# A change to a kernel

A Trainium2 kernel in Tile. Each change is traced through the code before it is run; then its result is given, and at the end why.

## The inputs

From the reference program:

~~~python
D_MODEL = 1024
BATCH = 1
SEQ = 512
DEPTH = 2
D_FF = 2816
MLSTM_HEADS = 4
MLSTM_HEAD_DIM = 64
MLSTM_WIDTH = MLSTM_HEADS * MLSTM_HEAD_DIM
MLSTM_CHUNK = 64
SSM_HEADS = 8
SSM_HEAD_DIM = 64
SSM_WIDTH = SSM_HEADS * SSM_HEAD_DIM
SSM_STATE = 128
SSM_GROUPS = 2
SSM_CONV = 4
SSM_CONV_DIM = SSM_WIDTH + 2 * SSM_GROUPS * SSM_STATE
SSM_CHUNK = 128
DIFF_HEADS = 4
DIFF_QK_DIM = 32
DIFF_V_DIM = 64
DIFF_WIDTH = DIFF_HEADS * DIFF_V_DIM
Q_BLOCK = 128
REL_BUCKETS = 32
REL_MAX_DIST = 128
D_MIX = MLSTM_WIDTH + SSM_WIDTH + DIFF_WIDTH
IN_SPLIT_SIZES = (MLSTM_WIDTH, MLSTM_WIDTH, MLSTM_WIDTH, MLSTM_WIDTH, MLSTM_HEADS, MLSTM_HEADS,
                  SSM_WIDTH, SSM_CONV_DIM, SSM_HEADS,
                  2 * DIFF_HEADS * DIFF_QK_DIM, 2 * DIFF_HEADS * DIFF_QK_DIM, DIFF_WIDTH)
D_IN = sum(IN_SPLIT_SIZES)
NORM_EPS = 1e-6
DEPTH_2 = 1
GRID_W = 64
CTX_LEN = 256
MIX_WIDTH = D_MODEL
DN_WIDTH = MIX_WIDTH // 2
DN_HEADS = 4
DN_HEAD_DIM = DN_WIDTH // DN_HEADS
def setup_inputs(seed=0):
    out = dict(first_inputs(seed))
    for name, value in second_inputs(seed + 1).items():
        if name != "x":
            out[name + "_2"] = value
    return out
def setup_inputs(seed=0):
    import zlib
    import numpy as np
    out = dict(_drawn_inputs(seed))
    spreads = {}
    factors = {'ssm_conv_b': 5.277,
     'ctx_2': 6.973,
     'c_ctx_2': 8.0,
     'b_mod_2': 8.0,
     'norm1_2': 8.0,
     'norm2_2': 8.0,
     'a_log_2': 3.73,
     'dn_norm_2': 8.0,
     'pool_scale_2': 4.297,
     'norm_f_2': 2.827}
    for name, (base, spread) in spreads.items():
        noise = np.random.default_rng([zlib.crc32(name.encode()), seed]).standard_normal(out[name].shape)
        drawn = base * np.exp(spread * noise) if base else spread * noise
        out[name] = __import__('jax').numpy.asarray(drawn.astype(out[name].dtype))
    for name, factor in factors.items():
        out[name] = (out[name] * factor).astype(out[name].dtype)
    return out
~~~

## The kernel

This version passes the check below. Parts that the changes do not touch are left out, as marked.

~~~python
import math
from contextlib import ExitStack
import numpy as np
import concourse.bacc as bacc
import concourse.bass as bass
import concourse.tile as tile
from concourse import mybir
from concourse.bass_utils import run_bass_kernel_spmd
F32 = mybir.dt.float32
F32R = mybir.dt.float32r
I32 = mybir.dt.int32
AF = mybir.ActivationFunctionType
OP = mybir.AluOpType
# ... lines 14 to 16 left out
S = 512
# ... lines 18 to 24 left out
def f32(t):
    return t.bitcast(F32)
def split(g, hi, lo, src):
    g.nc.scalar.copy(hi, src)
    g.nc.vector.tensor_sub(lo, src, f32(hi))
def load_w(g, src, cols, n=128, k=None):
    kt = src.shape[0] // 128
    k = k or kt
    raw = g.wraw.tile([128, 8 * WC], F32, name="wraw")[:, :kt * cols].rearrange("p (k c) -> p k c", c=cols)
    g.nc.sync.dma_start(raw, src.rearrange("(k p) c -> p k c", p=128))
    parts = []
    for k0 in range(0, kt, k):
        for c0 in range(0, cols, n):
            hi = g.wsp.tile([128, 4 * WC], F32R, name="whi")[:, :k * n].rearrange("p (k c) -> p k c", c=n)
# ... lines 39 to 42 left out
def mm3(g, out, lhs, rhs, k_list, pump=None):
# ... lines 44 to 57 left out
    nc.vector.tensor_scalar(i, x.bitcast(I32), 1, None, op0=OP.logical_shift_right)
# ... lines 59 to 69 left out
def row_stats(g, sqs, nt, pool):
# ... lines 71 to 81 left out
    pb = sm(g)
# ... lines 83 to 91 left out
def scaled_x(g, w, more=None):
# ... lines 93 to 96 left out
    sums = []
# ... lines 98 to 109 left out
def ffn(g, norm_w, w_gate, w_up, w_down, side, groups, steps, more=None):
# ... lines 111 to 113 left out
    for nch in groups:
        hs = []
        for c in range(c0, c0 + nch):
            wg = load_w(g, w_gate[:, c * 256:(c + 1) * 256], 256)
            wu = load_w(g, w_up[:, c * 256:(c + 1) * 256], 256)
            for m in range(2):
# ... lines 120 to 125 left out
                pu = fm_proj(g, xh, xl, wu[m])
# ... lines 127 to 145 left out
def bc(ap, shape):
    return ap.to_broadcast(shape)
# ... lines 148 to 181 left out
def fm_proj(g, xh, xl, w, c0=0, ks=range(NK), k0=0, pump=None):
    p = g.ps_m.tile([128, 512], F32, name="mm")
    wh, wl = w
    cs = slice(c0, c0 + 128)
# ... lines 186 to 202 left out
def sm(g):
    return g.ps_s.tile([128, 512], F32, name="sm")
def mixer(g, L, w_in, w_out):
    nc, M = g.nc, g.mix
    V = g.V[L]
    xh, xl, rt, rb = scaled_x(g, V["mix_norm"])
    load_rows(g, L)
    g.scr = lambda: M.tile([128, S + 4], F32, name="scr", bufs=14)
# ... lines 211 to 252 left out
    def scale_qk():
        pt = sm(g)
# ... lines 255 to 259 left out
        for t in (2, 3, 0, 1):
# ... lines 261 to 264 left out
            parts = [g.scr()[:, :S].bitcast(F32R) for _ in range(2)]
# ... lines 266 to 275 left out
    def gates():
# ... lines 277 to 286 left out
        pc = sm(g)
# ... lines 288 to 293 left out
        cs = M.tile([128, 80], F32, name="cs")
# ... lines 295 to 392 left out
def ssd(g, V, fm, G, ys):
# ... lines 394 to 399 left out
    def product(todo):
# ... lines 401 to 403 left out
        py = sm(g)
# ... lines 405 to 416 left out
        if c0 < NT - 1:
# ... lines 418 to 422 left out
            if c0:
                nc.vector.tensor_mul(h8(new), h8(prev), bc(etot[:, c0, :, None], [128, 8, 64]))
                nc.vector.tensor_add(new, new, pst)
            else:
                nc.scalar.copy(new, pst)
            prev = new
    for c in range(NT):
        ts = slice(c * 128, (c + 1) * 128)
        px = sm(g)
        for t in range(4):
            nc.tensor.transpose(px[:, t * 128:(t + 1) * 128], fm[t][:, ts], g.ident)
        xc = h8(g.scr()[:, :S])
        nc.vector.tensor_mul(xc, h8(px), bc(spl[:, c, 0:8][:, :, None], [128, 8, 64]))
        nc.vector.tensor_mul(h8(ysd[c]), h8(px), bc(V["D"][:, :, None], [128, 8, 64]))
        bt = xcd = None
        if c < NT - 1:
            pb = sm(g)
            for q in range(2):
                nc.tensor.transpose(pb[:, q * 128:(q + 1) * 128], fm[4 + q][:, ts], g.ident)
            bt = g.scr()[:, :256].rearrange("p (a b) -> p a b", a=2)
            nc.scalar.copy(bt, pb[:, 0:256].rearrange("p (a b) -> p a b", a=2))
            xcd = h8(g.scr()[:, :S])
            nc.gpsimd.tensor_mul(xcd, xc, bc(dec_in[:, c, :, None], [128, 8, 64]))
# ... lines 446 to 449 left out
        cb = g.scr()[:, :256].rearrange("p (a b) -> p a b", a=2)
        nc.scalar.copy(cb, pcb[:, 0:256].rearrange("p (a b) -> p a b", a=2))
        es = []
        for q in range(2):
            pa = sm(g)
            e = g.scr()[:, :S].rearrange("p (h d) -> p h d", h=4)
            for h in range(4):
                hh = 4 * q + h
                nc.tensor.matmul(pa[:, h * 128:(h + 1) * 128], bc(dtA[:, c, hh:hh + 1], [128, 128]), g.triu,
                                 start=True, stop=True)
                nc.vector.scalar_tensor_tensor(e[:, h, :], pa[:, h * 128:(h + 1) * 128], acs[:, c, hh:hh + 1], g.mneg,
                                               op0=OP.subtract, op1=OP.min)
            nc.scalar.activation(e, e, AF.Exp)
            nc.vector.tensor_mul(e, e, bc(cb[:, q:q + 1, :], [128, 4, 128]))
# ... lines 464 to 472 left out
    while G.get("z") != 2:
        yield
    ssq = M.tile([128, NT, 2], F32, name="ssq")
    sq = g.scr()[:, :256]
# ... lines 477 to 484 left out
    for c in range(NT):
        for q in range(2):
            y = ys[1 + q][:, c, :]
            nc.vector.scalar_tensor_tensor(y, y, srn[:, c, q:q + 1], V["snorm"][:, q * 256:(q + 1) * 256],
# ... lines 489 to 491 left out
def mlstm(g, gt, G, qk, vx, ycat):
# ... lines 493 to 496 left out
    pt = sm(g)
    for i in range(NT):
        nc.tensor.transpose(pt[0:4, i * 128:(i + 1) * 128], a[:, i, :], g.ident)
    aT = g.scr()[0:4, :S]
    nc.vector.tensor_copy(aT, pt[0:4, :])
# ... lines 502 to 505 left out
    for i in range(NT):
        nc.tensor.transpose(pg[:, 4 * i:4 * i + 4], Gr[:, i * 128:(i + 1) * 128], g.ident[0:4, 0:4])
# ... lines 508 to 513 left out
    def product(h, P):
        pn = sm(g)
        for i in range(NT):
            for j in range(i + 1):
                nc.tensor.matmul(pn[:, 66 * i:66 * i + 66], P[j][:, (i - j) * 128:(i - j + 1) * 128], vx[:, j, h, :],
                                 start=(j == 0), stop=(j == i))
        nc.scalar.copy(num[:, h], pn[:, 0:264].rearrange("p (c d) -> p c d", d=66))
        nsq = g.scr()[:, :256].rearrange("p (c d) -> p c d", d=64)
# ... lines 522 to 524 left out
    for h in range(4):
        pr = slice(64 * (h % 2), 64 * (h % 2) + 64)
        pG = sm(g)
        nc.tensor.matmul(pG, bc(g.ident[0:4, h:h + 1], [4, 128]), Gr, start=True, stop=True)
        P = []
        for j in range(NT):
            W = S - 128 * j
            d = g.scr()[:, :W]
            js = slice(j * 128, (j + 1) * 128)
# ... lines 534 to 536 left out
            if W > 128:
                nc.scalar.activation(d[:, 128:], pG[:, 128 * (j + 1):], AF.Exp, scale=-1.0, bias=a[:, j, h:h + 1])
            pq = sm(g)
            nc.tensor.matmul(pq[:, :W], qk[1, h // 2][pr, js], qk[0, h // 2][pr, j * 128:], start=True, stop=True)
            nc.vector.tensor_mul(d, d, pq[:, :W])
# ... lines 542 to 562 left out
    for h in range(4):
        nc.vector.tensor_mul(num[:, h, :, 0:64], num[:, h, :, 0:64], bc(mrn[:, h, :, None], [128, NT, 64]))
        y = ycat[:, :, h * 64:(h + 1) * 64]
        nc.gpsimd.tensor_mul(y, y, num[:, h, :, 0:64])
def attention(g, V, ks, qkd, dv, ycat):
# ... lines 568 to 573 left out
    def load_q(m):
        for r, i in enumerate((0, 0, 1)):
            src = qkd[i, m % 2, :, (m // 2) * 128:(m // 2 + 1) * 128].rearrange("(g p) t -> p g t", p=32)
            nc.sync.dma_start(f32(qt)[32 * r:32 * r + 32, m % 2], src)
# ... lines 578 to 580 left out
    for n in range(len(units) + 3):
        if n >= 3:
# ... lines 583 to 585 left out
            aT = aTs.pop(n - 3)
# ... lines 587 to 589 left out
            if h == 3:
                o = ycat[:, i, :]
                nc.scalar.copy(o, po[:, 0:256])
                sq = g.scr()[:, :256]
                nc.scalar.activation(sq, o, AF.Square)
                nc.vector.reduce_sum(oss[:, i, :], sq.rearrange("p (h d) -> p h d", h=4), axis=AX.X)
        if 2 <= n < len(units) + 2:
            i, h = units[n - 2]
            W = 128 * (i + 1)
            pr = prs.pop(n - 2)
            pT = sm(g)
            for j in range(i + 1):
                nc.tensor.transpose(pT[:, j * 128:(j + 1) * 128], pr[:, j * 128:(j + 1) * 128], g.ident)
            aT = g.scr()[:, :S]
            nc.scalar.copy(aT[:, 0:W], pT[:, 0:W])
            aTs[n - 2] = aT
        if n < len(units):
# ... lines 607 to 609 left out
            W = 128 * (i + 1)
            pr = [g.scr()[:, 0:W] for _ in range(2)]
            mx = M.tile([128, 2], F32, name="amx", bufs=2)
            su = M.tile([128, 2], F32, name="asu", bufs=2)
            for e in range(2):
                p = sm(g)
                nc.tensor.matmul(p[:, :W], qt[0:96, h // 2, 2 * (h % 2) + e], ks[2 * h + e][0:96, 0:W],
                                 start=True, stop=True)
                nc.vector.tensor_tensor_reduce(pr[e], p[:, :W], g.bias[:, h, S - W:], 1.0, -3e38,
# ... lines 619 to 624 left out
            nc.vector.tensor_scalar(pr[1], pr[1], su[:, 1:2], V["nlam"], op0=OP.mult, op1=OP.mult)
# ... lines 626 to 632 left out
    for i in range(NT):
        o = ycat[:, i, :].rearrange("p (h d) -> p h d", h=4)
        nc.vector.tensor_mul(o, o, bc(orn[:, i, :, None], [128, 4, 64]))
        nc.gpsimd.tensor_mul(o, o, bc(V["subln"][:, None, :], [128, 4, 64]))
def modulation(g, I):
    nc, P = g.nc, g.sd
# ... lines 639 to 645 left out
    nc.vector.tensor_add(fold, g.ident[:, 0:32], g.ident[:, 32:64])
    nc.vector.tensor_add(fold, fold, g.ident[:, 64:96])
    nc.vector.tensor_add(fold, fold, g.ident[:, 96:128])
    for b in range(3):
        accs = [P.tile([128, 2048], F32, name=f"macc{i}") for i in range(2 if b == 0 else 1)]
        for k in range(NK):
            w = P.tile([128, 2048], F32, name="mw", bufs=2)
            nc.sync.dma_start(w, I["w_mod"][k * 128:(k + 1) * 128, b * 2048:(b + 1) * 2048])
            for i, acc in enumerate(accs):
# ... lines 655 to 660 left out
        for i, acc in enumerate(accs):
# ... lines 662 to 669 left out
            dst = g.modc if i else g.mod[:, 16 * b:16 * b + 16]
            nc.vector.tensor_add(dst, p[:, 0:16], v["b_mod"][:, 16 * b:16 * b + 16])
def norm_mod(g, xs, n, norm, shift, scale, hi, lo, pool, ring):
    nc = g.nc
    nt = n // 128
# ... lines 675 to 681 left out
    rt, rb = row_stats(g, (acc, sq), nt, pool)
# ... lines 683 to 700 left out
def delta_gates(g, ab, nt, pool, pre):
    nc = g.nc
    def t(n):
        return pool.tile([128, nt, 8], F32, name=pre + n, bufs=1)
    r = {}
    u, la = t("gu"), t("la")
    nc.vector.tensor_add(u, ab[:, :, 0:8], bc(g.V2["dt_bias"][:, None, :], [128, nt, 8]))
    softplus(g, la, u, pool)
    nc.vector.tensor_mul(la, la, bc(g.V2["negA"][:, None, :], [128, nt, 8]))
    nc.vector.tensor_scalar(la, la, -127.0, None, op0=OP.max)
    be = t("be")
    nc.scalar.activation(be, ab[:, :, 8:16], AF.Exp, scale=-1.0)
    nc.vector.tensor_scalar(be, be, 1.0, None, op0=OP.add)
    nc.vector.reciprocal(be, be)
    a, rest = t("a"), t("rest")
# ... lines 716 to 725 stand in the diff
        for d, tri in ((0, g.triu), (1, g.tril)):
            nc.tensor.matmul(pv[:, 0, i, :, 4 * d:4 * d + 4], tri, src[:, :, 4 * d:4 * d + 4], start=True, stop=True)
# ... lines 728 to 733 stand in the diff
    nc.vector.tensor_add(ex[:, 1], sums[:, 0, 0], sums[:, 0, 1])
    nc.vector.tensor_add(ex[:, 2], sums[:, 1, 0], sums[:, 1, 1])
    nc.vector.tensor_sub(ex[:, 3], sums[:, 0, 1], sums[:, 1, 1])
    nc.scalar.activation(ex, ex, AF.Exp)
    r["etot"], r["eg"] = ex[:, 2], ex[:, 0]
    r["neg_eg"], r["beta"], r["nbeta"], r["btail"] = t("neg"), t("bex"), t("nbe"), t("bt")
    nc.vector.tensor_scalar(r["neg_eg"], ex[:, 0], -1.0, None, op0=OP.mult)
# ... lines 741 to 743 left out
    r["tri"], r["id"] = g.tri_r, g.id_r
    return r
def hv(t):
    return t.rearrange("p (h d) -> p h d", h=4)
CS = 8 * (16 * 128 + 16)
def matrices(t):
    return bass.AP(tensor=t.tensor, offset=t.offset, ap=[[128, 128], [CS, 8], [1, 128]])
def prep_keys(g, kraw, nt, P, kt, kf):
    nc = g.nc
    pq = sm(g)
    for h in range(4):
        sq = P["scr"]()[:, :nt * 128]
        nc.scalar.activation(sq, kraw[h], AF.Square)
        for c in range(nt):
            nc.tensor.matmul(pq[:, 4 * c + h:4 * c + h + 1], sq[:, c * 128:(c + 1) * 128], g.ones[:, 0:1],
                             start=True, stop=True)
    st = P["pool"].tile([128, nt, 4], F32, name=P["pre"] + "kst")
    nc.vector.tensor_scalar(st, pq[:, 0:4 * nt].rearrange("p (c h) -> p c h", h=4), 1e-6, None, op0=OP.add)
    rn = P["pool"].tile([128, nt, 4], F32, name=P["pre"] + "krn")
    rsqrt(g, rn, st, P["pool"], P["pre"] + "k")
    yield
    for c in range(nt):
        p = sm(g)
        for h in range(4):
            nc.tensor.transpose(p[:, h * 128:(h + 1) * 128], kraw[h][:, c * 128:(c + 1) * 128], g.ident)
        nc.vector.tensor_mul(hv(kt[c]), hv(p), bc(rn[:, c, :, None], [128, 4, 128]))
        yield
    for c in range(nt):
        p = sm(g)
        for h in range(4):
            nc.tensor.transpose(p[:, h * 128:(h + 1) * 128], kt[c][:, h * 128:(h + 1) * 128], g.ident)
        nc.scalar.copy(kf[c], p)
        yield
def turn_values(g, vraw, nt, vt):
    for c in range(nt):
        p = sm(g)
        for h in range(4):
            g.nc.tensor.transpose(p[:, h * 128:(h + 1) * 128], vraw[h][:, c * 128:(c + 1) * 128], g.ident)
        g.nc.scalar.copy(vt[c], p)
        yield
def delta_round(g, cs, kf, gates, P, out, q=None):
    nc, pool = g.nc, P["pool"]
# ... lines 786 to 809 stand in the diff
        yield
    scr = g.dscr[g.dn % 2]
    g.dn += 1
    nc.sync.dma_start(matrices(scr[0]), Q)
    if q is not None:
        while len(q) < 4:
# ... lines 816 to 826 stand in the diff
    out["b"] = True
    D = pool.tile([64, 16, 16], F32, name="dl_D", bufs=1)
    X = pool.tile([64, 16, 16], F32, name="dl_X", bufs=P["xb"])
    XT = pool.tile([64, 16, 16], F32, name="dl_XT", bufs=P["xb"])
    def blocks(t, m0):
        a = scr[t]
        return bass.AP(tensor=a.tensor, offset=a.offset + m0 * CS, ap=[[CS // 8, 32], [128, 16], [1, 16]])
    nc.sync.dma_start(D[0:32], blocks(0, 0))
    nc.sync.dma_start(XT[32:64], blocks(0, 4))
    nc.vector.tensor_copy(D[32:64], XT[32:64].rearrange("p a b -> p b a"))
    nc.gpsimd.tensor_copy(X.rearrange("p a b -> p (a b)"), g.eye16[0:64, :])
    yield
    for i in range(1, 16):
        t = P["scr"]()[0:64, :256]
        tv = t[:, :i * i].rearrange("p (a b) -> p a b", b=i)
        nc.vector.tensor_mul(tv, X[:, 0:i, 0:i].rearrange("p j c -> p c j"), bc(D[:, 0:i, i][:, None, :], [64, i, i]))
        nc.vector.reduce_sum(X[:, i, 0:i], tv, axis=AX.X)
        if i % 4 == 3:
            yield
    nc.vector.tensor_copy(XT, X.rearrange("p a b -> p b a"))
    for t, m0, src in ((1, 0, X), (2, 4, X), (2, 0, XT), (1, 4, XT)):
        nc.sync.dma_start(blocks(t, m0), src[8 * m0:8 * m0 + 32])
# ... lines 849 to 881 stand in the diff
    U, at = res["u"], res.get("at")
    def four(lhs, rhs):
        p = sm(g)
        for h in range(4):
            hs = slice(h * 128, (h + 1) * 128)
            nc.tensor.matmul(p[:, hs], lhs(h, hs), rhs(h, hs), start=True, stop=True)
        return p
    def scaled(dst, p, col, add):
        for h in range(4):
            hs = slice(h * 128, (h + 1) * 128)
            nc.vector.scalar_tensor_tensor(dst[:, hs], p[:, hs], col(h), add[:, hs], op0=OP.mult, op1=OP.add)
    x, u, ud = {}, {}, {}
    for d, c in enumerate(cs):
        if st[d] is None:
            x[d] = vt[c]
            continue
        x[d] = P["scr"]()[:, :S]
        p = four(lambda h, hs: kf[c][:, hs], lambda h, hs: st[d][:, hs])
        scaled(x[d], p, lambda h: gates["neg_eg"][:, c, 4 * d + h:4 * d + h + 1], vt[c])
    yield
    for d, c in enumerate(cs):
        p = four(lambda h, hs: U[:, 4 * d + h, :], lambda h, hs: x[d][:, hs])
        if not last:
            ud[d] = P["scr"]()[:, :S]
            nc.vector.tensor_mul(hv(ud[d]), hv(p), bc(gates["btail"][:, c, 4 * d:4 * d + 4][:, :, None], [128, 4, 128]))
        if q is not None:
            u[d] = P["scr"]()[:, :S]
            nc.scalar.copy(u[d], p)
    yield
    old = list(st)
    if not last:
        for d, c in enumerate(cs):
            p = four(lambda h, hs: kt[c][:, hs], lambda h, hs: ud[d][:, hs])
            n = P["s"](d)
            if st[d] is None:
                nc.scalar.copy(n, p)
            else:
                scaled(n, st[d], lambda h: gates["etot"][:, c, 4 * d + h:4 * d + h + 1], p)
            st[d] = n
        yield
    if q is not None:
        for d, c in enumerate(cs):
            p = four(lambda h, hs: at[:, 4 * d + h, :], lambda h, hs: u[d][:, hs])
# ... lines 925 to 928 left out
            p = four(lambda h, hs: q[h][:, c * 128:(c + 1) * 128], lambda h, hs: old[d][:, hs])
            scaled(o_acc[c], p, lambda h: gates["eg"][:, c, 4 * d + h:4 * d + h + 1], o_acc[c])
            yield
def delta_ab(g, xh, xl, n, pool, pre, ring):
    nc = g.nc
    nt = n // 128
# ... lines 935 to 938 left out
    nc.scalar.copy(t, p[0:16, :n])
    yield
    p = sm(g)
    for i in range(nt):
        nc.tensor.transpose(p[:, 16 * i:16 * i + 16], t[:, i * 128:(i + 1) * 128], g.ident[0:16, 0:16])
    ab = pool.tile([128, nt, 16], F32, name=pre + "ab")
    nc.vector.tensor_copy(ab, p[:, 0:16 * nt].rearrange("p (c h) -> p c h", h=16))
    return ab
def context(g, I):
    nc, P = g.nc, g.sd
# ... lines 949 to 960 left out
    gates = delta_gates(g, ab, 2, P, "c_")
# ... lines 962 to 971 left out
    kt, kf, vt = [[P.tile([128, S], F32, name="c_" + nm, bufs=2) for _ in range(2)] for nm in ("kt", "kf", "vt")]
    mem = dict(scr=ring, pool=P, pre="c_", xb=1, free=lambda: True)
    yield from prep_keys(g, raw[0:4], 2, mem, kt, kf)
# ... lines 975 to 977 left out
    for r in range(2):
# ... lines 979 to 982 left out
        yield from delta_round(g, (r, 1 - r), kf, gates, mem, res)
        yield from delta_scan(g, (r, 1 - r), st, kt, kf, vt, res, gates, mem)
    g.st = st
def token_mixer(g, I):
    nc, P = g.nc, g.dp
    v = g.V2
    rows = P.tile([128, 128], F32, name="t_rows")
    r0 = I["vecr2"]
    nc.scalar.dma_start(rows, bass.AP(tensor=r0.tensor, offset=r0.offset + 16, ap=[[0, 128], [1, 128]]))
# ... lines 992 to 1003 left out
    mem = dict(scr=ring, pool=P, pre="t_", xb=1)
# ... lines 1005 to 1021 left out
            next(ab)
    except StopIteration as s:
        ab = s.value
    gates = delta_gates(g, ab, NT, P, "t_")
    kt, kf, vt = [[P.tile([128, S], F32, name="t_" + nm, bufs=4) for _ in range(NT)] for nm in ("kt", "kf", "vt")]
    qs = []
    st = list(g.st)
    o_acc = {}
# ... lines 1030 to 1036 stand in the diff
        m = dict(mem, e=lambda: place[0], q=lambda: place[1 + r % 2], t=lambda: place[3], w=lambda: place[4],
                 free=lambda: r == 0 or "u" in res[r - 1])
        yield from delta_round(g, chunks[r], kf, gates, m, res[r], qs)
    def scan(r):
        while "u" not in res[r] or not vt_done:
            yield
        for c in chunks[r]:
            if c not in o_acc:
                o_acc[c] = P.tile([128, S], F32, name="t_raw", bufs=4)
        yield from delta_scan(g, chunks[r], st, kt, kf, vt, res[r], gates, mem, o_acc, qs, first=r < 2,
                              last=r == NT - 1)
    def recurrence():
        rounds, scans = [], [scan(r) for r in range(NT)]
        started = 0
        while scans:
# ... lines 1052 to 1054 left out
            for gens in (rounds, scans):
                for gen in gens[:2 if gens is rounds else 1]:
                    if next(gen, gens) is gens:
# ... lines 1058 to 1060 left out
    side.add(prep_keys(g, raw, NT, mem, kt, kf))
# ... lines 1062 to 1079 left out
    for c in range(2):
        uh, ul = [b4(F32R).rearrange("p (i c) -> p i c", i=NT) for _ in range(2)]
        ps = tok_proj(g, xh, xl, load_w(g, w_in[:, 528 + c * 256:784 + c * 256], 256, 256, 4), 256)
        for i, p in enumerate(ps):
            split(g, uh[:, i, :], ul[:, i, :], p[:, :256])
            side.pump(2)
        for q in (2 * c, 2 * c + 1):
            box = []
            raw_b = g.wraw.tile([128, 8 * WC], F32, name="wraw")[:, :2048].rearrange("p (k c) -> p k c", c=S)
            nc.sync.dma_start(raw_b, I["box"][q].rearrange("(k p) t -> p k t", p=128))
            for h in range(2):
                b = g.wsp.tile([128, 4 * WC], F32R, name="whi")[:, :1024].rearrange("p (k c) -> p k c", c=S)
                nc.scalar.copy(b, raw_b[:, 2 * h:2 * h + 2, :])
                box += [b[:, 0, :], b[:, 1, :]]
            p = g.ps_m.tile([128, 512], F32, name="mm")
            us = slice((q % 2) * 128, (q % 2 + 1) * 128)
# ... lines 1096 to 1103 left out
            pw = P.tile([128, 128], F32, name="t_pw")
# ... lines 1105 to 1110 left out
    for c in range(2):
        ps = tok_proj(g, xh, xl, load_w(g, w_in[:, 16 + c * 256:272 + c * 256], 256, 256, 4), 256)
        for i, p in enumerate(ps):
# ... lines 1114 to 1121 left out
    for c in range(NT):
        sq = ring()
        nc.scalar.activation(sq, o_acc[c], AF.Square)
        nc.vector.reduce_sum(oss[:, c, :], hv(sq), axis=AX.X)
# ... lines 1126 to 1128 left out
    for c in range(NT):
        for h in range(4):
            hs = slice(h * 128, (h + 1) * 128)
            nc.vector.scalar_tensor_tensor(o_acc[c][:, hs], o_acc[c][:, hs], orn[:, c, h:h + 1], rows,
# ... lines 1133 to 1136 left out
    for k in range(4):
        split(g, yh[:, 4 + k, :], yl[:, 4 + k, :], yp[:, k, :])
    for k in range(4):
        p = sm(g)
        for i in range(NT):
            nc.tensor.transpose(p[:, i * 128:(i + 1) * 128], o_acc[i][:, k * 128:(k + 1) * 128], g.ident)
        split(g, yh[:, k, :], yl[:, k, :], p)
# ... lines 1144 to 1158 left out
def route(g, raw, rt, cst, P, aff, place):
    nc = g.nc
    mx = P.tile([128, NT], F32, name="r_mx")
    nc.vector.tensor_mul(aff, raw.rearrange("p (i e) -> p i e", e=16), bc(rt[:, :, None], [128, NT, 16]))
    nc.vector.tensor_add(aff, aff, bc(cst[:, None, :], [128, NT, 16]))
    nc.vector.reduce_max(mx, aff, axis=AX.X)
    nc.vector.tensor_sub(aff, aff, bc(mx[:, :, None], [128, NT, 16]))
# ... lines 1166 to 1168 left out
    nc.vector.tensor_mul(aff, aff, bc(mx[:, :, None], [128, NT, 16]))
    p = sm(g)
    for i in range(NT):
        nc.tensor.transpose(p[0:16, i * 128:(i + 1) * 128], aff[:, i, :], g.ident)
# ... lines 1173 to 1182 left out
    nc.vector.tensor_tensor_scan(pl, bc(g.ones[0:16, 0:1], [16, S]), a, 0.0, op0=OP.mult, op1=OP.add)
# ... lines 1184 to 1186 left out
    for i in range(NT):
        nc.tensor.transpose(p[:, 16 * i:16 * i + 16], pl[:, i * 128:(i + 1) * 128], g.ident[0:16, 0:16])
    nc.vector.tensor_copy(place, p[:, 0:64].rearrange("p (i e) -> p i e", e=16))
    yield
def moe(g, I, P, x_out):
# ... lines 1192 to 1200 left out
    def load():
        n = len(loaded)
        w, b, k = chunks[n]
        src = I["e_" + w][b, k]
        place = n % (NR + 5) - (NR - 2)
        if place < 2 or place >= 5:
            raw = g.wraw.tile([128, 8 * WC], F32, name="wraw")[:, :2 * D] if 0 <= place < 2 else place_of()
            raw = raw.rearrange("p (j c) -> p j c", j=2)
            nc.sync.dma_start(raw, src)
            loaded.append([raw[:, 0], raw[:, 1]])
        else:
            raw = [g.wsp.tile([128, 4 * WC], F32, name=nm)[:, :D] for nm in ("whi", "wlo")]
            for j in range(2):
                nc.sync.dma_start(raw[j], src[:, j])
# ... lines 1215 to 1219 left out
    for k in range(NK):
        nc.tensor.matmul(ps[:, 0:16], bc(shift[:, k:k + 1], [128, 128]), wr[:, k, :], start=(k == 0),
                         stop=(k == NK - 1))
    cst = P.tile([128, 16], F32, name="r_cst")
    nc.scalar.copy(cst, ps[:, 0:16])
    nc.gpsimd.tensor_mul(wr, wr, bc(w[:, :, None], [128, NK, 16]))
    acc, sq = stat_tiles(g)
    pr = sm(g)
    def logits(k):
        for i in range(NT):
            nc.tensor.matmul(pr[:, 16 * i:16 * i + 16], g.x[k][:, i * 128:(i + 1) * 128], wr[:, k, :],
                             start=(k + i == 0), stop=(k == NK - 1 and i == NT - 1), skip_group_check=True)
# ... lines 1232 to 1255 left out
    for q in range(2):
        for i in range(NT):
            p = sm(g)
            for k in range(4):
                nc.tensor.transpose(p[:, k * 128:(k + 1) * 128], xw[4 * q + k][:, i * 128:(i + 1) * 128], g.ident)
            nc.scalar.copy(ht[:, i, q * 512:(q + 1) * 512], p)
# ... lines 1262 to 1266 left out
    pj = [slice(0, 64), slice(64, 128)]
    def gather(b):
        oh = ohs[b] = P.tile([128, NT, 2, 64], F32, name="e_oh")
        for j in range(2):
            e = 2 * b + j
            nc.vector.tensor_tensor(oh[:, :, j, :], bc(place[:, :, e:e + 1], [128, NT, 64]),
                                    bc(g.iota[:, None, :], [128, NT, 64]), op=OP.is_equal)
        xe[b] = P.tile([128, NK, 2, 64], F32, name="e_x", bufs=2)
        yield
        for q in range(2):
# ... lines 1277 to 1284 left out
            (nc.scalar.copy if q else nc.vector.tensor_copy)(
                xe[b][:, 4 * q:4 * q + 4].rearrange("p k j c -> p (k j c)"), p)
    def turn(b):
        oh = ohs[b]
        p = sm(g)
        for i in range(NT):
            nc.tensor.transpose(p[:, i * 128:(i + 1) * 128], oh[:, i].rearrange("p j c -> p (j c)"), g.ident)
        oht[b] = P.tile([128, S], F32R, name="e_oht", bufs=3)
        nc.scalar.copy(oht[b], p)
        pa = sm(g)
        for i in range(NT):
            nc.tensor.matmul(pa[:, 0:2], oh[:, i].rearrange("p j c -> p (j c)"), aff[:, i, 2 * b:2 * b + 2],
                             start=(i == 0), stop=(i == NT - 1))
        for j in range(2):
            nc.vector.tensor_copy(affs[pj[j], b:b + 1], pa[pj[j], j:j + 1])
        yield
    used = [0]
    def product(lhs):
        ps = [g.ps_m.tile([128, 512], F32, name="mm") for _ in range(2)]
        for k in range(NK):
# ... lines 1305 to 1308 left out
            for h in range(2):
                for j in range(2):
                    nc.tensor.matmul(ps[h][pj[j], :], lhs(k, j), raw[j][:, h * 512:(h + 1) * 512], start=(k == 0),
                                     stop=(k == NK - 1), skip_group_check=True)
            side.pump()
        return ps
    def turn_hidden(b, hs):
        yield
        hid[b] = P.tile([128, NK, 2, 64], F32, name="e_hid", bufs=2)
        for q in range(2):
            p = sm(g)
            for k in range(4):
                nc.tensor.transpose(p[:, k * 128:(k + 1) * 128], hs[q][:, k * 128:(k + 1) * 128], g.ident)
            (nc.scalar.copy if q else nc.vector.tensor_copy)(
# ... lines 1323 to 1335 left out
    for b in range(NB + 1):
        if b < NB:
# ... lines 1338 to 1341 left out
            hs = [P.tile([128, 512], F32, name="e_hs", bufs=4) for _ in range(2)]
            for h in range(2):
                th = P.tile([128, S], F32, name="e_full", bufs=2)
                nc.scalar.activation(th, pg[h], AF.Tanh, scale=0.5)
                nc.vector.scalar_tensor_tensor(hs[h], th, 1.0, pg[h], op0=OP.add, op1=OP.mult)
            pu = product(lambda k, j: xe[b][:, k, j, :])
            for h in range(2):
                nc.vector.tensor_mul(hs[h], hs[h], pu[h])
            side.q.insert(0, turn_hidden(b, hs))
# ... lines 1351 to 1378 left out
def t5_bucket(rel):
    n = np.maximum(rel, 0)
    nf = np.maximum(n, 1).astype(np.float32)
    large = 16 + (np.log(nf / np.float32(16)) / np.float32(math.log(8.0)) * np.float32(16)).astype(np.int32)
    return np.where(n < 16, n, np.minimum(large, 31))
def constants():
    p = np.arange(128)
    q = np.arange(128)[None, :]
    pc = p[:, None]
    le = (pc <= q)
    parts = {
        "ident": pc == q,
        "triu": le,
        "tril": pc >= q,
        "mneg": np.where(le, 0.0, -1e30),
        "mnegb": np.where(pc >= q, 0.0, -1e30),
        "mpos": np.where(le, 0.0, 1e30),
        "exch": pc + q == 127,
        "ones": np.ones((128, 128)),
        "blk": (pc // 32) == np.arange(4)[None, :],
        "offd": pc != q,
        "iota": np.broadcast_to(1 + q[:, :64], (128, 64)),
# ... lines 1401 to 1411 stand in the diff
        ends = np.cumsum([parts[n].shape[1] for n in names])
        at.append({n: slice(int(e) - parts[n].shape[1], int(e)) for n, e in zip(names, ends)})
    x = np.arange(640)
    rel = 511 - x
    oneh = np.zeros((33, 640 + 512), np.float32)
    b = t5_bucket(rel)
    oneh[b[rel >= 0], x[rel >= 0]] = 1.0
# ... lines 1419 to 1423 left out
def boxes():
    m, ic = [], []
    def axis(n, w):
        lo = np.clip(np.arange(n) - w // 2, 0, n)
        hi = np.clip(np.arange(n) - w // 2 + w, 0, n)
        f = np.arange(n)[:, None]
        return ((f >= lo) & (f < hi)).astype(np.float32)
    for w in (2, 4, 8, 16):
        b = np.kron(axis(S // 64, w), axis(64, w))
        cnt = b.sum(0)
        m.append(b - np.diag(cnt))
        ic.append(np.float32(1) / cnt)
    return np.stack(m).astype(np.float32), np.stack(ic).astype(np.float32)
def fm(v):
    return np.ascontiguousarray(v.reshape(-1, 128).T)
def host_inputs(a):
    f = {k: np.asarray(v) for k, v in a.items()}
    r = {}
    r["xT"] = np.ascontiguousarray(f["x"][0].T)
# ... lines 1443 to 1452 left out
    r["w_in"] = np.ascontiguousarray(np.concatenate(
# ... lines 1454 to 1456 left out
    for L in range(2):
        vf += [fm(f["ffn1_norm_w"][L]), fm(f["mix_norm_w"][L]), fm(f["ffn2_norm_w"][L])]
        vf += [fm(f["ssm_conv_w"][L, q]) for q in range(4)] + [fm(f["ssm_conv_b"][L])]
        vf += [fm(np.tile(f["diff_q_norm_w"][L].reshape(-1), 2)), fm(np.tile(f["diff_k_norm_w"][L].reshape(-1), 2))]
# ... lines 1461 to 1466 left out
    for n in ("gate", "up", "down"):
        r["e_" + n] = np.ascontiguousarray(f[f"w_{n}_2"][0].reshape(8, 2, NK, 128, D).transpose(0, 2, 3, 1, 4))
    r["vecr2"] = np.concatenate([f["dt_bias_2"][0].reshape(-1), f["a_log_2"][0].reshape(-1), f["dn_norm_2"][0]])
    r["w_mod"] = f["w_mod_2"][0]
    r["ctxT"] = np.ascontiguousarray(f["ctx_2"][0].T)
    w = f["w_in_2"][0]
    r["w_in2"] = np.ascontiguousarray(np.concatenate([w[:, 1536:], w[:, :1536]], 1))
# ... lines 1474 to 1476 left out
    r["vecf"] = np.ascontiguousarray(np.concatenate(vf, 1))
    r["vecr"] = np.ascontiguousarray(np.concatenate(vr))
# ... lines 1479 to 1481 left out
def load_rows(g, L):
# ... lines 1483 to 1490 left out
    v = g.V[L]
# ... lines 1492 to 1509 left out
def setup(g, I, P0):
    nc = g.nc
    C = g.const
    _, at, _ = constants()
    cst = C.tile(list(I["cst"].shape), F32, name="cst")
# ... lines 1515 to 1520 left out
    vecf = C.tile(list(I["vecf"].shape), F32, name="vecf")
# ... lines 1522 to 1527 left out
    g.V = []
    for L in range(2):
# ... lines 1530 to 1536 left out
        g.V.append(v)
    v = dict(norm1=tf(8), norm2=tf(8), b_mod=tf(48), conv_w=tf(48), pool_scale=tf(4), c=tf(16), norm_f=tf(8))
    nc.vector.tensor_scalar(v["conv_w"], v["conv_w"], 0.5, None, op0=OP.mult)
    r2 = C.tile([128, 16], F32, name="row2")
# ... lines 1541 to 1545 left out
    g.mod = C.tile([128, 48], F32, name="mod")
    g.modc = C.tile([128, 16], F32, name="modc")
def spread(g, I):
    nc, P = g.nc, g.sd
# ... lines 1550 to 1560 left out
    scr = g.dram.tile([4, 640], F32, name="bscr")
    nc.sync.dma_start(scr, row)
    g.bias_d = g.dram.tile([4, 128, S], F32, name="biasd")
    for h in range(4):
        m = P.tile([128, S], F32, name="bflip", bufs=2)
        nc.sync.dma_start(m, bass.AP(tensor=scr.tensor, offset=scr.offset + h * 640, ap=[[1, 128], [1, S]]))
# ... lines 1567 to 1569 left out
        nc.scalar.copy(m2, p)
        nc.sync.dma_start(g.bias_d[h], m2)
        yield
    z = P.tile([128, 4, 128], F32, name="bflip", bufs=2)
    nc.gpsimd.memset(z, 0.0)
    g.dscr = []
    g.dn = 0
    for i in range(2):
# ... lines 1578 to 1584 stand in the diff
    _, at, _ = constants()
    cst = C.tile(list(I["cst2"].shape), F32, name="cst2")
# ... lines 1587 to 1600 stand in the diff
    nc = tc.nc
    with ExitStack() as st:
        def pool(name, bufs=1, **k):
            return st.enter_context(tc.tile_pool(name=name, bufs=bufs, **k))
        g.const, g.wraw, g.wsp, g.act = pool("const"), pool("wrawp", 2), pool("wspp", 3), pool("act")
        g.ps_m, g.ps_s = pool("psm", 4, space=PSUM), pool("pss", 4, space=PSUM)
        g.dram = pool("dram", space=bass.MemoryType.DRAM)
# ... lines 1608 to 1612 left out
        def ffn_phase(L, part, side_work=None, groups=(4, 4, 3), steps=1):
            side = Side()
            with ExitStack() as s2:
# ... lines 1616 to 1620 left out
                if side_work is spread:
                    more = [g.sd.tile([128, S], F32, name=f"more{i}") for i in range(2)]
                ffn(g, g.V[L][part + "_norm"], *[I[f"{part}_{w}"][L] for w in ("gate", "up", "down")], side, groups,
# ... lines 1624 to 1633 left out
        setup2(g, I, pool("const2"))
        with tc.tile_pool(name="small2", bufs=1) as g.small:
            ffn_phase(1, "ffn2", context, (3, 3, 3, 2), 2)
        with tc.tile_pool(name="dp", bufs=1) as g.dp:
            y = token_mixer(g, I)
        with tc.tile_pool(name="moe", bufs=1) as P:
            moe(g, I, P, mixer_out(g, I, *y))
# ... lines 1641 to 1647 stand in the diff
    with tile.TileContext(nc) as tc:
        body(tc, I, out)
    if not nc.is_finalized():
        nc.finalize()
    results = run_bass_kernel_spmd(nc, [arrays], core_ids=[0])
    return np.ascontiguousarray(results.results[0]["out"].T)[None]
~~~

## The check

Each version is built for the chip and then run in the instruction-level simulator with its race detector on. The run must end, and the outputs must be finite and agree with the reference within bounds. A version can fail by a data race, a semaphore race, a deadlock, NaN or inf, wrong values, a read of memory that it has not written, or a refusal by the build. The simulator fills memory that was never written with NaN and refuses most reads of bytes that still belong to an earlier tile. Tile gives a tile its slot at its first write; tiles of one tag take their slots in the order in which the code first writes them, while other ready work may be reordered; a deadlock over slots is found when the kernel is built. The race detector takes semaphore waits and drains, with what follows from them, as order. Queue order serves between TensorE's matmuls and transposes, except in the row-tile case below; on another engine it does not order a compute instruction's write after an earlier compute instruction's read, whatever the distance. It also counts as data races, when nothing orders them, two engines on one PSUM bank and 32-partition quadrant, reads included; two matmuls from different row tiles of one tiling mode into one bank and quadrant; and two Pool instructions in which different Q7 cores both read or both write the same 16 partitions, the cores being counted from each operand's start partition. A wait on an engine's compute instruction covers its earlier compute instructions. Most reads of SBUF or PSUM bytes last written under another tensor's name are refused, padding included.

## Change 1, to the kernel above

~~~diff
--- before.py
+++ after.py
@@ -716,10 +716,8 @@
     nc.vector.tensor_scalar(a, la, -786432.0, None, op0=OP.add)
     nc.vector.tensor_scalar(a, a, 786432.0, None, op0=OP.add)
     nc.vector.tensor_sub(rest, la, a)
-    r["parts"] = [pool.tile([128, nt, 8], F32R, name=pre + n, bufs=1) for n in ("pa", "pb", "pc", "pn")]
-    nc.vector.tensor_copy(r["parts"][0], a)
-    split(g, r["parts"][1], r["parts"][2], rest)
-    nc.vector.tensor_scalar(r["parts"][3], a, -1.0, None, op0=OP.mult)
+    r["na"] = pool.tile([128, nt, 8], F32R, name=pre + "pn", bufs=1)
+    nc.vector.tensor_scalar(r["na"], a, -1.0, None, op0=OP.mult)
     p = sm(g)
     pv = p[:, :32 * nt].rearrange("p (s a c h) -> p s a c h", s=2, a=2, h=8)
     for i, src in enumerate((a, rest)):
@@ -728,6 +726,15 @@
         nc.tensor.matmul(pv[:, 1, i], g.ones, src, start=True, stop=True)
     sums = pool.tile([128, 2, 2, nt, 8], F32, name=pre + "sums", bufs=1)
     nc.vector.tensor_copy(sums, pv)
+    parts = pool.tile([128, nt, 4, 8], F32R, name=pre + "parts", bufs=1)
+    for i in range(2):
+        split(g, parts[:, :, 2 * i], parts[:, :, 2 * i + 1], sums[:, 0, i])
+    rows = r["rows"] = pool.tile([128, nt * 128], F32R, name=pre + "rw", bufs=1)
+    nc.gpsimd.memset(f32(rows), 0.0)
+    pt = sm(g)
+    for i in range(nt):
+        nc.tensor.transpose(pt[0:32, i * 128:(i + 1) * 128], f32(parts[:, i]).rearrange("p a b -> p (a b)"), g.ident)
+    nc.scalar.copy(rows[0:32, :], pt[0:32, :nt * 128])
     ex = pool.tile([128, 4, nt, 8], F32, name=pre + "gex", bufs=1)
     nc.vector.tensor_add(ex[:, 0], sums[:, 0, 0], sums[:, 0, 1])
     nc.vector.tensor_sub(sums[:, 0], sums[:, 1], sums[:, 0])
@@ -786,24 +793,35 @@
     e = P["e"]()
     for d, (tri, mask) in enumerate(gates["tri"]):
         p = sm(g)
-        pa, pb, pc, pn = [t[:, cs[d], 4 * d:4 * d + 4] for t in gates["parts"]]
+        pn = gates["na"][:, cs[d], 4 * d:4 * d + 4]
         nc.tensor.matmul(hv(p), tri, bc(pn[:, :, None], [128, 4, 128]), start=True, stop=False, skip_group_check=True)
         nc.tensor.matmul(hv(p), gates["id"], bc(mask[:, None, :], [128, 4, 128]), start=False, stop=False,
                          skip_group_check=True)
         for h in range(4):
-            for t in (pa, pb, pc):
-                nc.tensor.matmul(p[:, h * 128:(h + 1) * 128], bc(t[:, h:h + 1], [128, 128]), tri, start=False,
-                                 stop=t is pc, skip_group_check=True)
+            nc.tensor.matmul(p[:, h * 128:(h + 1) * 128], bc(g.stkd_r[:, 4 * d + h:4 * d + h + 1], [128, 128]),
+                             gates["rows"][:, cs[d] * 128:(cs[d] + 1) * 128], start=False, stop=True,
+                             skip_group_check=True)
         ed = e[:, 4 * d:4 * d + 4, :]
         nc.scalar.activation(ed, hv(p), AF.Exp)
         nc.vector.tensor_mul(ed, ed, bc(gates["nbeta"][:, cs[d], 4 * d:4 * d + 4][:, :, None], [128, 4, 128]))
         yield
     Q = P["q"]()
-    for d in range(2):
+    def inner(name, c, rhs):
+        kept = P.get("kept")
+        if kept is not None and (name, c) in kept:
+            return kept[name, c]
         p = sm(g)
         for h in range(4):
             hs = slice(h * 128, (h + 1) * 128)
-            nc.tensor.matmul(p[:, hs], kf[cs[d]][:, hs], kf[cs[d]][:, hs], start=True, stop=True)
+            nc.tensor.matmul(p[:, hs], kf[c][:, hs], rhs(h, hs), start=True, stop=True)
+        if kept is None:
+            return p
+        t = kept[name, c] = P["keep"]()
+        nc.scalar.copy(t, p)
+        return t
+    for d in range(2):
+        c = cs[d]
+        p = inner("k", c, lambda h, hs: kf[c][:, hs])
         Qd, ed = Q[:, 4 * d:4 * d + 4, :], e[:, 4 * d:4 * d + 4, :]
         nc.vector.tensor_mul(Qd, ed, hv(p))
         nc.gpsimd.tensor_mul(Qd, Qd, bc(g.offd[:, None, :], [128, 4, 128]))
@@ -816,11 +834,8 @@
             yield
         at = P["at"]()
         for d in range(2):
-            p = sm(g)
-            for h in range(4):
-                hs = slice(h * 128, (h + 1) * 128)
-                nc.tensor.matmul(p[:, hs], kf[cs[d]][:, hs], q[h][:, cs[d] * 128:(cs[d] + 1) * 128],
-                                 start=True, stop=True)
+            c = cs[d]
+            p = inner("q", c, lambda h, hs: q[h][:, c * 128:(c + 1) * 128])
             nc.vector.tensor_mul(at[:, 4 * d:4 * d + 4, :], e[:, 4 * d:4 * d + 4, :], hv(p))
             yield
         out["at"] = at
@@ -849,33 +864,49 @@
     yield
     while not P["free"]():
         yield
-    T, U = P["t"](), P["u"]()
-    nc.sync.dma_start(T, matrices(scr[1]))
-    nc.sync.dma_start(U, matrices(scr[2]))
-    yield
-    for lev in range(3):
-        W = P["w"]()
-        for d in range(2):
-            p = sm(g)
-            for h in range(4):
-                m = 4 * d + h
-                nc.tensor.matmul(p[:, h * 128:(h + 1) * 128], Q[:, m, :], T[:, m, :], start=True, stop=True)
-            nc.scalar.copy(W[:, 4 * d:4 * d + 4, :], hv(p))
-        yield
+    halves = [slice(0, 64), slice(64, 128)]
+    T, U, W = P["t"](), P["u"](), P["w"]()[:, :, 0:64]
+    T, V = T[:, :, 0:64], T[:, :, 64:128]
+    for t, dst in ((1, T), (2, V)):
+        for r, hf in enumerate(halves):
+            nc.sync.dma_start(dst[hf], matrices(scr[t])[hf, :, hf])
+    for d in range(2):
+        nc.gpsimd.memset(U[halves[1 - d], 4 * d:4 * d + 4, halves[d]], 0.0)
+    yield
+    def blocks(lhs, rhs):
+        p = sm(g).rearrange("p (m c) -> p m c", m=8)
+        for m in range(8):
+            for hf in halves:
+                nc.tensor.matmul(p[hf, m, :], lhs(hf, m), rhs[hf, m, :], start=True, stop=True, skip_group_check=True)
+        return p
+    for lev in range(2):
+        nc.scalar.copy(W, blocks(lambda hf, m: Q[hf, m, hf], T))
+        yield
+        pu = blocks(lambda hf, m: W[hf, m, :], V)
+        p = blocks(lambda hf, m: V[hf, m, :], W)
         for d in range(2):
             ds = slice(4 * d, 4 * d + 4)
-            pu = sm(g)
-            for h in range(4):
-                m = 4 * d + h
-                nc.tensor.matmul(pu[:, h * 128:(h + 1) * 128], W[:, m, :], U[:, m, :], start=True, stop=True)
-            if lev < 2:
-                p = sm(g)
-                for h in range(4):
-                    m = 4 * d + h
-                    nc.tensor.matmul(p[:, h * 128:(h + 1) * 128], U[:, m, :], W[:, m, :], start=True, stop=True)
-                nc.vector.copy_predicated(T[:, ds, :], bc(g.mrg[:, lev, d, :][:, None, :], [128, 4, 128]), hv(p))
-            nc.vector.copy_predicated(U[:, ds, :], bc(g.mrg[:, lev, 1 - d, :][:, None, :], [128, 4, 128]), hv(pu))
-            yield
+            for dst, src, i in ((T, p, d), (V, pu, 1 - d)):
+                nc.vector.copy_predicated(dst[:, ds, :], bc(g.mrg[:, lev, i, :][:, None, :], [128, 4, 64]), src[:, ds, :])
+        yield
+    p = sm(g)[:, 0:256].rearrange("p (h c) -> p h c", h=4)
+    for h in range(4):
+        for d in range(2):
+            c, a = halves[d], halves[1 - d]
+            nc.tensor.matmul(p[a, h, :], Q[c, 4 * d + h, a], T[c, 4 * d + h, :], start=True, stop=True,
+                             skip_group_check=True)
+    nc.vector.tensor_copy(W[:, 0:4, :], p)
+    for hf, copy in zip(halves, (nc.scalar.copy, nc.gpsimd.tensor_copy)):
+        copy(U[hf, :, hf], V[hf])
+    yield
+    p = sm(g)[:, 0:256].rearrange("p (h c) -> p h c", h=4)
+    for h in range(4):
+        for d in range(2):
+            c, a = halves[d], halves[1 - d]
+            nc.tensor.matmul(p[c, h, :], W[a, h, :], V[a, 4 * d + h, :], start=True, stop=True, skip_group_check=True)
+    for d in range(2):
+        (nc.scalar.copy if d else nc.vector.tensor_copy)(U[halves[d], 4 * d:4 * d + 4, halves[1 - d]], p[halves[d]])
+    yield
     out["u"] = U
 def delta_scan(g, cs, st, kt, kf, vt, res, gates, P, o_acc=None, q=None, first=True, last=False):
     nc = g.nc
@@ -1030,7 +1061,8 @@
     place = [g.xpool.tile([128, 2 * S], F32, name="x").rearrange("p (m d) -> p m d", m=8) for _ in range(5)]
     spare = [[t, s, t] for t, s in zip([P.tile([128, S], F32, name=f"t_s{d}") for d in range(2)], st)]
     mem.update(at=lambda: P.tile([128, 8, 128], F32, name="t_at", bufs=2),
-               u=lambda: P.tile([128, 8, 128], F32, name="t_u", bufs=2), s=lambda d: spare[d].pop())
+               u=lambda: P.tile([128, 8, 128], F32, name="t_u", bufs=2), s=lambda d: spare[d].pop(),
+               kept={}, keep=lambda: P.tile([128, S], F32, name="t_keep", bufs=8))
     res = [{} for _ in range(NT)]
     chunks = [(r, NT - 1 - r) for r in range(NT)]
     def round_(r):
@@ -1401,11 +1433,12 @@
         "eye16": np.broadcast_to(np.eye(16).reshape(1, 256), (128, 256)),
     }
     mrg = []
-    for b in (16, 32, 64):
+    for b in (16, 32):
         low = (pc // (2 * b) == q // (2 * b)) & (pc % (2 * b) >= b) & (q % (2 * b) < b)
-        mrg += [low, low.T]
+        mrg += [np.tile(m[:64, :64], (2, 1)) for m in (low, low.T)]
     parts["mrg"] = np.concatenate(mrg, 1)
-    late = ("tril", "mnegb", "offd", "iota", "eye16", "mrg")
+    parts["stkd"] = (pc < 32) & (pc % 8 == np.arange(8)[None, :])
+    late = ("tril", "mnegb", "offd", "iota", "eye16", "mrg", "stkd")
     cst, at = [], []
     for names in ([n for n in parts if n not in late], late):
         cst.append(np.ascontiguousarray(np.concatenate([parts[n].astype(np.float32) for n in names], 1)))
@@ -1578,7 +1611,7 @@
         ts = [g.dram.tile([1, 8 * CS], F32, name=f"ds{i}{j}") for j in range(3)]
         for t in ts[1:]:
             for m in (0, 4):
-                nc.gpsimd.dma_start(matrices(t)[:, m:m + 4], z)
+                nc.sync.dma_start(matrices(t)[:, m:m + 4], z)
         g.dscr.append(ts)
 def setup2(g, I, C):
     g.w_in2 = I["w_in2"]
@@ -1587,14 +1620,18 @@
     g.nc.scalar.dma_start(cst, I["cst2"])
     for n, sl in at[1].items():
         setattr(g, n, cst[:, sl])
-    g.mrg = g.mrg.bitcast(I32).rearrange("p (l d c) -> p l d c", l=3, d=2)
+    g.mrg = g.mrg.bitcast(I32).rearrange("p (l d c) -> p l d c", l=2, d=2)
     g.s0 = [C.tile([128, S], F32, name=f"s0{d}") for d in range(2)]
     g.wr = C.tile([128, NK, 16], F32, name="wr")
     g.nc.scalar.dma_start(g.wr, I["w_router"].rearrange("(k p) e -> p k e", p=128))
-    r = C.tile([128, 5, 128], F32R, name="cst2r")
-    for i, src in enumerate((g.triu, g.mneg, g.tril, g.mnegb, g.ident)):
-        g.nc.scalar.copy(r[:, i], src)
-    g.tri_r, g.id_r = [(r[:, 0], r[:, 1]), (r[:, 2], r[:, 3])], r[:, 4]
+    r = C.tile([128, 5 * 128 + 8], F32R, name="cst2r")
+    srcs = (g.triu, g.mneg, g.tril, g.mnegb, g.ident)
+    for i, src in enumerate(srcs):
+        g.nc.scalar.copy(r[:, i * 128:(i + 1) * 128], src)
+    g.stkd_r = r[:, 640:648]
+    g.nc.scalar.copy(g.stkd_r, g.stkd)
+    r = [r[:, i * 128:(i + 1) * 128] for i in range(5)]
+    g.tri_r, g.id_r = [(r[0], r[1]), (r[2], r[3])], r[4]
 def body(tc, I, out):
     g = G()
     g.nc, g.tc = tc.nc, tc
@@ -1641,7 +1678,7 @@
             final(g, out, P)
 def kernel(**inputs):
     arrays = host_inputs(inputs)
-    nc = bacc.Bacc("TRN2", target_bir_lowering=False, num_devices=1)
+    nc = bacc.Bacc("TRN2", target_bir_lowering=False, num_devices=1, dynamic_dma_scratch_size=1024)
     I = {k: nc.dram_tensor(k, v.shape, mybir.dt.from_np(v.dtype), kind="ExternalInput").ap()
          for k, v in arrays.items()}
     out = nc.dram_tensor("out", (D, S), F32, kind="ExternalOutput").ap()
~~~

### Trace

1. Hunks in order.
 - `delta_gates`: the tiles "pa", "pb", "pc" go. `na` (F32R) stays under tag "pn". New are `parts` [128,nt,4,8] F32R, `rows` [128,nt*128] F32R and one "sm" bank `pt`.
 - `delta_round` gates: three matmuls per head become one, `stkd_r` column against `rows`.
 - `inner`: optional SBUF cache, tag "t_keep", 8 slots.
 - Merge loop: three 128-wide levels become two levels on 64x64 diagonal blocks plus one cross merge. T and V share the `P["t"]` tile; U is built by memset and copies.
 - `token_mixer`: `kept`, `keep`. Constants: `mrg` is 4x64 columns, `stkd` is 8.
 - The zero fill moves from the gpsimd queue to sync. `cst2r` becomes flat with 8 more columns. The DMA scratch is set to 1024.

2. Gate algebra. Does one matmul replace three? Old: sum over k of t[k,h]·tri[k,j], for pa, pb and pc, which is the running sum at j. `sums[:, 0, i]` is `tri` against a (i=0) and rest (i=1), with columns 4d..4d+3 using that direction's triangle. `parts[:, :, 2*i]` and `2*i+1` hold hi and lo. The transpose of `parts[:, i]` as (a b) puts row 8a+b in partition 0..31. `stkd` is 1 where k<32 and k%8 equals the column, so column 4d+h adds the four rows for that head. The index agrees for d=0,h=0 (rows 0, 8, 16, 24) and d=1,h=3 (rows 7, 15, 23, 31).

3. Are rows 32..127 of `rows` defined? `nc.gpsimd.memset(f32(rows), 0.0)` writes all 128 partitions; the scalar copy overwrites 0..31 afterwards, and Tile orders that overlap. Zero is exact in F32R. `f32(qt)` in `attention` already writes an F32R tile through an F32 view. Tag "t_rw" differs from "t_rows".

4. Precision. a is a multiple of 2^-4, clamped at -127, so a running sum reaches 16256 at most: 18 bits, held by hi plus lo. Adding A and R in one pass rounds at about 2^-10 near that size. Where la is clamped, rest is 0 and the sum is exact; where decay is small, sums are small. The exponent error stays at or below about 1e-3 on the worst intermediate heads, and those keep only near-diagonal terms. A small loss, not a likely failure.

5. `sums` is changed later by `nc.vector.tensor_sub(sums[:, 0], ...)`. The splits read it earlier in code, on ScalarE and VectorE, so Tile holds the write back. PSUM: `pv` is last read by the copy into `sums`, before `pt` is written; 4 slots suffice.

6. Cache. Rounds use chunks (0,3), (1,2), (2,1), (3,0). Rounds 0 and 1 create ("k",0..3) and ("q",0..3): 8 tiles for 8 slots. Rounds 2 and 3 only hit. `dict(mem, ...)` copies the reference, so `kept` is shared. Each tile is written by `nc.scalar.copy(t, p)` at once, and with 8 tiles for 8 slots no slot is ever awaited. The product depends on c alone, not on d, so reuse gives the same numbers. In `context`, `P.get("kept")` is None and the bank comes back. The lambdas using c run before c changes.

7. Name reuse: `blocks(t, m0)` is rebound as `blocks(lhs, rhs)`. The last DMA using the first form stands above the second `def`, so each call finds its own.

8. First blocks call, lev 0, m=0, hf=0:64: lhs Q[0:64,0,0:64], rhs T[0:64,0,:], out p[0:64,0,:]. The next has hf=64:128, out p[64:128,0,:]. Row tile 0 writes quadrants 0 and 1, row tile 64 writes quadrants 2 and 3, up to m=7. Eight times 64 fp32 is 2 KiB, one bank. Could row tiles meet in a quadrant? Never here. Each matmul has start and stop with nothing accumulated, so cleared bits do no harm; as the Trainium skill's PSUM page states, a clear touches bits, not data.

9. Merge mathematics. Old W = QᵀT, pu = WᵀU, p = UᵀW. With T and U block diagonal at 64, only diagonal blocks matter for merges at 16 and 32; masks `low[:64,:64]` tiled twice fit both halves. T takes mask d, V takes 1-d, as before. Cross, d=0: W[a,c] = Q[c,a]ᵀT[c], with c=0:64 and a=64:128. Then U[c,a] = W[a]ᵀV[a], placed at U[0:64,0:4,64:128], the old low.T region. d=1 mirrors it. Row tile c to quadrants a, and the other to the opposite half: disjoint again.

10. U coverage: for m 0..3, the diagonal comes from the two V copies, [0:64,64:128] from the last copy, [64:128,0:64] from the memset; m 4..7 mirrored. T and V are filled by four DMAs of [64,8,64] from `scr[1]` and `scr[2]`, whose off-block bytes the zero fill wrote. W is written whole by `nc.scalar.copy`.

11. The last two copies read one bank, ScalarE at 64..127 and VectorE at 0..63: different quadrants. `gpsimd.tensor_copy` reads V and writes U, both SBUF. Copy-predicated operands all start at partition 0.

12. Pool order. The memset `U[64:128, 0:4, 0:64]` and the copy `U[64:128, :, 64:128]` start at partition 64, where cores counted from the start are 0..3. The full-height `nc.gpsimd.tensor_mul(Qd, ...)` puts cores 4..7 there. The copy needs V after its merges, which need Q through `blocks(Q[hf, m, hf])`, hence after this round's Pool multiply. The memset into a fresh slot shows no such dependence, and a following full-height Pool operation may touch other bytes of those partitions. Read literally, the check's rule could count this pair. Whether Tile adds a wait for it no printed line shows; Tile supplies the semaphores here, and no bytes are shared without an edge. This stays open.

13. Space: +16384 (keep), +2048 (`rows`), +512 (`parts`), -384 (old tiles), -1984 plus 32 (constants) is +16608 bytes. If the scratch was 16 KiB, 1024 gives back 15360, net about +1.2 KiB. The total cannot be formed from what is printed. Smaller scratch matters to gpsimd DMAs; the printed one moved to sync.

14. Slots for U: its first write stays at the place where the old DMA wrote it, behind `P["free"]()`, so the slot order is unchanged. T and W are fixed places, reused only after "u" of the round before.

15. Weighing: values, coverage, PSUM quadrants and slot counts close. The riskiest new access is the partition-64 Pool memset of U, which only a literal reading of the Pool core rule would fail; next comes the space margin. The row-tile matmuls, the other candidate, close on `p[hf, m, :]`. Forecast: it more likely passes, with a data race as the main alternative.

Verdict before the run: it passes the check (chance of passing: 62 in 100).

### Result

The version passed the check.

## Why change 1 passed

A near version deadlocked:

~~~text
DeadlockException: Deadlock detected!
Tile t_rows_16840 (needed by I-16841, InstMemset from kernel.py::733) is waiting for a slot of tag 't_rows' (without tag= or offset=, a tile's tag is its name) of pool 'dp' (bufs=1); all of that tag's slots are held by t_rows_16503.
Tile dl_X_17519 (needed by I-17524, InstTensorCopy from kernel.py::852) is waiting for a slot of tag 'dl_X' (without tag= or offset=, a tile's tag is its name) of pool 'dp' (bufs=1); all of that tag's slots are held by dl_X_17287.
[cut]
~~~

From that version to this one:

~~~diff
--- before.py
+++ after.py
@@ -730,5 +730,5 @@
     for i in range(2):
         split(g, parts[:, :, 2 * i], parts[:, :, 2 * i + 1], sums[:, 0, i])
-    rows = r["rows"] = pool.tile([128, nt * 128], F32R, name=pre + "rows", bufs=1)
+    rows = r["rows"] = pool.tile([128, nt * 128], F32R, name=pre + "rw", bufs=1)
     nc.gpsimd.memset(f32(rows), 0.0)
     pt = sm(g)
~~~

The near version broke on a tag name. `token_mixer` holds `rows = P.tile([128, 128], F32, name="t_rows")` in pool `dp`. Its printed late read is the `scalar_tensor_tensor` that scales `o_acc[c]` by `orn` and `rows`. `delta_gates(g, ab, NT, P, "t_")` now makes another `rows` tile from the same pool with `bufs=1`.

In the near version its name was `pre + "rows"`, again `t_rows`. The message gives the rule: without `tag=` or `offset=` a tile's tag is its name, and all slots of that tag were held by `t_rows_16503`. The memset of `t_rows_16840` needs that slot. The older tile frees it only after its last reader, which needs finished `o_acc`; that comes from `delta_scan`, which needs `U` from `delta_round`, whose gates read `gates["rows"]`. That closes the cycle. The `dl_X` wait is likely a follower: an earlier round cannot move on, so its `dl_X` slot stays held.

`name=pre + "rw"` gives the tag `t_rw`, a slot of its own, and is the only line that differs. In `context` the pool is `g.sd` and the prefix `c_`, so the `t_rows` tile is not involved there. The near version's deadlock was found at build, so it gives no program for a chip.

The trace in hindsight. Step 3 decided it: 'Tag "t_rw" differs from "t_rows"'. It did not follow how long the older tile lives, and step 15 ranked the Pool memset as the risk instead.

Step 13 is false in "+16608 bytes": 16384 + 2048 + 512 - 384 = 18560, and the constants net -2048 + 32 + 32 = -1984, giving 16576. The 32 of `cst2r` was counted twice. The net of about 1.2 KiB still holds if the scratch was 16 KiB, which was a guess.

The pass settles, for this check, the precision doubt of step 4, the Pool pair of step 12 and the space of step 13. It does not show what ordered the Pool pair, nor anything about a chip.

To carry over. When a change adds a tile under a name built from a prefix, compare the finished name with every tile of the same pool; with `bufs=1`, check that an equal name's earlier tile is not read after work that needs the new one.
